# A change to a kernel

A Trainium2 kernel in raw Bass. Each change is traced through the code before it is run; then its result is given, and at the end why.

## The inputs

From the reference program:

~~~python
D_MODEL = 1024
BATCH = 1
SEQ = 256
DEPTH = 2
MLA_HEADS = 8
MLA_NOPE = 64
MLA_ROPE = 32
MLA_QK = MLA_NOPE + MLA_ROPE
MLA_V = 64
Q_LORA = 384
KV_LORA = 256
ROPE_THETA = 10000.0
Q_BLOCK = 128
MLA_WIDTH = MLA_HEADS * MLA_V
HG_HEADS = 4
HG_DK = 128
HG_DV = 128
HG_CHUNK = 32
HG_KW = HG_HEADS * HG_DK
HG_WIDTH = HG_HEADS * HG_DV
D_FF = -(-8 * D_MODEL // (3 * 256)) * 256
NORM_EPS = 1e-6
IN_SPLITS = (Q_LORA, KV_LORA, MLA_ROPE, HG_KW, HG_KW, HG_WIDTH, HG_WIDTH, D_MODEL, D_MODEL)
D_IN = sum(IN_SPLITS)
HEAD_DIM = 64
N_ATTN_HEADS = 8
N_KV_HEADS = 2
GQA_GROUP = N_ATTN_HEADS // N_KV_HEADS
ATTN_WIDTH = N_ATTN_HEADS * HEAD_DIM
KV_WIDTH = N_KV_HEADS * HEAD_DIM
ROPE_DIM = HEAD_DIM // 4
ROPE_THETA_2 = 500000.0
DILATED_PATTERNS = ((128, 1), (512, 4), (2048, 16))
ATTN_BLOCK = 128
SSM_HEAD_DIM = 64
SSM_HEADS = 16
SSM_INNER = SSM_HEADS * SSM_HEAD_DIM
SSM_GROUPS = 2
D_STATE = 128
CONV_WIDTH = 4
CHUNK = 128
CONV_CH = SSM_INNER + 2 * SSM_GROUPS * D_STATE
def setup_inputs(seed=0):
    out = dict(first_inputs(seed))
    for name, value in second_inputs(seed + 1).items():
        if name != "x":
            out[name + "_2"] = value
    return out
def setup_inputs(seed=0):
    import zlib
    import numpy as np
    out = dict(_drawn_inputs(seed))
    spreads = {}
    factors = {'mla_norm_cq': 8.0,
     'mla_norm_ckv': 8.0,
     'mla_q_norm': 8.0,
     'mla_k_norm': 8.0,
     'hg_out_norm': 3.833,
     'conv_b_2': 5.426,
     'ssm_norm_2': 14.013,
     'norm_ffn_2': 3.865,
     'final_norm_2': 8.146}
    for name, (base, spread) in spreads.items():
        noise = np.random.default_rng([zlib.crc32(name.encode()), seed]).standard_normal(out[name].shape)
        drawn = base * np.exp(spread * noise) if base else spread * noise
        out[name] = __import__('jax').numpy.asarray(drawn.astype(out[name].dtype))
    for name, factor in factors.items():
        out[name] = (out[name] * factor).astype(out[name].dtype)
    return out
~~~

## The kernel

This version passes the check below. Parts that the changes do not touch are left out, as marked.

~~~python
import math
from contextlib import ExitStack
import numpy as np
import concourse.bass as bass
from concourse import mybir
F32 = mybir.dt.float32
F32R = mybir.dt.float32r
I32 = mybir.dt.int32
U8 = mybir.dt.uint8
ALU = mybir.AluOpType
ACT = mybir.ActivationFunctionType
AX = mybir.AxisListType
P = 128
T = 256
NT = T // P
D = 1024
KD = D // P
DEPTH = 2
FF = 2816
FW = 256
FSTEPS = FF // FW
RING = 6
SLOT = 1024
QL, KVL, RA = 384, 256, 32
HA, NOPE, DQK, DV = 8, 64, 96, 64
HG, DK = 4, 128
# ... lines 27 to 30 left out
SH, SP, SI, SN = 16, 64, 1024, 128
# ... lines 32 to 36 left out
C_ID, C_TRI, C_BIASA, C_BIASB = 0, 128, 256, 640
C_COS, C_SIN, C_INV, C_END = 1024, 1056, 1088, 1096
G_CQ, G_CKV, G_QK, G_HG = 0, QL, QL + KVL, QL + KVL + 2 * DQK
G_SSM = 0
M_X, M_CQ, M_CKV, M_QK, M_HG, M_Y, M_H, RS = 0, 2, 4, 8, 40, 48, 50, 64
class Progress:
    def __init__(self, nc, ctx, name, table):
        self.sem = ctx.enter_context(nc.semaphore(name))
        self.table, self.old = table.setdefault(name, {}), dict(table.setdefault(name, {}))
        self.k, self.layer = 0, None
    def begin(self, layer):
        self.layer = layer
# ... lines 49 to 59 left out
    def at(self, layer, name):
        return self.sem, (self.old[layer, name] if self.old else 1)
    def now(self, layer):
        return self.sem, self.k
class Chunk:
    def __init__(self, name, weight, rows, col, ncols, nk, ktiles, stat, tile0, wide=False):
        self.name, self.weight, self.rows, self.col, self.ncols = name, weight, rows, col, ncols
# ... lines 67 to 108 left out
    halves, first, last = whole("pb1"), whole("wo0"), whole("wo1")
# ... lines 110 to 139 left out
        self.slot_no, self.turn, self.before, self.pair, self.pair_turn = {}, {}, {}, {}, {}
# ... lines 141 to 171 left out
CH_A, PLAN_A = plan_a()
CH_B, PLAN_B = plan_b()
ORD = (Order(CH_A, PLAN_A), Order(CH_B, PLAN_B))
# ... lines 175 to 187 left out
OPERANDS = (
# ... lines 189 to 201 left out
LOOK = RING - 1
LAYERS = [(block, l) for block in range(2) for l in range(DEPTH)]
# ... lines 204 to 213 left out
def build(nc, A, out, table):
    ctx = ExitStack()
    with ctx:
        def sb(name, shape, dt=F32):
            return ctx.enter_context(nc.sbuf_tensor(name, shape, dt))
        def sem(name):
            return ctx.enter_context(nc.semaphore(name))
# ... lines 221 to 228 left out
        gains = sb("gains", [P, D])
        gcol = sb("gcol", [P, 2, KD])
        gqk = sb("gqk", [P, 2])
        const = sb("const", [P, C_END])
        masks = sb("masks", [P, 8, P], U8)
        lbs = sb("lbs", [P, 2, HG])
        lbw = sb("lbw", [P, 16])
        lbc = sb("lbc", [P, 2, HG])
        small = sb("small", [P, 208])
        halves = sb("halves", [P, 2])
        epsilons = sb("epsilons", [P, 32])
        ssm = sb("ssm", [P, 352])
        rows = sb("rows", [P, P])
# ... lines 242 to 244 left out
        misc = [ctx.enter_context(nc.psum_tensor(f"misc{i}", [P, 512], F32)) for i in range(4)]
        ident = const[:, C_ID:C_ID + P]
        tri = const[:, C_TRI:C_TRI + P]
        stat = {"h": (h_hi, h_lo), "st": (st_hi, st_lo)}
        def carve(at, *shape):
            v = arena[:, at:at + int(np.prod(shape))]
            names = "abcd"[:len(shape)]
            if len(shape) == 1:
                return v
# ... lines 254 to 259 stand in the diff
        zm = carve(4096, NT, 672)
        X = carve(4096, 2, 1024)
        zq = carve(6144, NT, 512)
        zf = carve(7168, NT, 512)
        vh = carve(8192, NT, 512)
        sg = carve(9216, NT, 512)
        QK = carve(10240, NT, 16, DQK)
        hQ, hK, hP, hR = (carve(18432 + 1024 * i, 1024) for i in range(4))
        AT = carve(22528, HG, 3, P)
# ... lines 269 to 288 left out
        dt_u, dt_m, dt_v, dt_a = (ssm[:, 48 + 32 * i:80 + 32 * i] for i in range(4))
# ... lines 290 to 292 left out
        cosb, sinb, angs = ssm[:, 256:272], ssm[:, 272:288], ssm[:, 288:304]
        turns_, wrap = ssm[:, 304:320], ssm[:, 320:336]
        posf = ssm[:, 336:338]
        posi = sb("posi", [P, NT], I32)
        PE, AC, DV_, PO = (Progress(nc, ctx, n, table) for n in
# ... lines 298 to 311 stand in the diff
        def landed_at(g):
            return landed[g % RING], LANDINGS[g]
        def words(g):
            layer, s = SLOTS[g]
            return ORD[layer[0]].words(s)
        def previous(layer):
            n = LAYERS.index(layer)
# ... lines 319 to 344 stand in the diff
                        sp.dma_start(gqk[0:NOPE, i:i + 1], src.rearrange("a d -> d a"),
                                     allow_slow_non_contiguous=True).then_inc(par_in, 16)
                    for name, at, n in (("mla_norm_cq", G_CQ, QL), ("mla_norm_ckv", G_CKV, KVL), ("mla_q_norm", G_QK, DQK), ("mla_k_norm", G_QK + DQK, DQK), ("hg_out_norm", G_HG, DK)):
                        sp.dma_start(gains[:, at:at + n], row(name, l, n)).then_inc(par_in, 16)
                else:
                    sp.dma_start(gains[:, G_SSM:G_SSM + SI], row("ssm_norm_2", l, SI)).then_inc(par_in, 16)
                    for i, name in enumerate(("dt_bias_2", "a_log_2", "d_skip_2")):
# ... lines 352 to 358 stand in the diff
                block, l = layer
                suffix = "_2" if block else ""
                g = BASE[layer] + s
                freed(g)
                place = w_raw[:, g % RING, :]
                if kind == "gu":
                    dst = place.rearrange("p (k u n) -> p k u n", k=2, u=2)
                    for u, name in enumerate(("w_gate", "w_up")):
                        row0 = l * D + 2 * q * P
                        src = A[name + suffix][row0:row0 + 2 * P, i * FW:(i + 1) * FW]
                        sp.dma_start(dst[:, :, u, :], src.rearrange("(k p) n -> p k n", p=P))\
                            .then_inc(landed[g % RING], 16)
                else:
                    row0 = l * FF + i * FW + q * P
                    sp.dma_start(place, A["w_down" + suffix][row0:row0 + P, :]).then_inc(landed[g % RING], 16)
            def layer_loads(layer):
                block, l = layer
                o = ORD[block]
                for s, (name, i) in enumerate(o.slot_of):
# ... lines 378 to 380 left out
                    freed(g)
                    row0 = l * c.rows + k0 * P
# ... lines 383 to 388 stand in the diff
                        for q in range(4):
                            ffn_load(layer, s + q, "gu", i, q)
                        s += 4
                    if i >= 1:
                        for q in range(2):
                            ffn_load(layer, s + q, "dn", i - 1, q)
# ... lines 395 to 408 stand in the diff
        def _(pe):
            def product(dst, st, k, t, rhs_hi, rhs_lo, first, last):
                hi, lo = st
                cols = slice(t * P, (t + 1) * P)
# ... lines 413 to 419 stand in the diff
            def run_slot(layer, name, i):
                block = layer[0]
                o = ORD[block]
# ... lines 423 to 425 left out
                if i == 0:
                    for pr in ((0, 1) if c.wide else (o.pair[name],)):
                        n = o.pair_turn[name, pr]
                        if n == 0:
                            if previous(layer):
                                pe.wait_ge(*DV_.at(previous(layer), f"x_ffn{2 * pr + 1}"))
# ... lines 432 to 483 left out
            def weigh(layer, g):
# ... lines 485 to 495 left out
                mm.then_inc(*PE.mark(f"O{g}"))
            def shared(layer, name):
                block = layer[0]
# ... lines 499 to 506 stand in the diff
                            pe.wait_ge(*DV_.at(layer, f"wo{i // 2}.t{t}"))
                        elif previous(layer):
                            pe.wait_ge(*DV_.at(previous(layer), f"x_ffn{2 * (i // 2) + t}"))
                        for kk in range(2):
                            at, k = kk * T + t * P, 2 * i + kk
                            tr = pe.transpose(b[:, at:at + P], x[:, t, k * P:(k + 1) * P], ident)
                    tr.then_inc(*PE.mark(name))
# ... lines 514 to 531 left out
            def shared_a(layer, name, kind, i):
# ... lines 533 to 537 left out
                elif kind in ("hqT", "hfT"):
                    src = zq if kind == "hqT" else zf
# ... lines 540 to 547 left out
                elif kind.startswith("G") and name != "GX":
# ... lines 549 to 554 left out
                    for n, (hd, t) in enumerate((hd, t) for hd in (2 * pr, 2 * pr + 1) for t in range(NT)):
                        cols = slice(hd * T + t * P, hd * T + (t + 1) * P)
# ... lines 557 to 647 left out
            def feed_forward(layer):
# ... lines 649 to 716 left out
                for i in range(2, FSTEPS - 1):
                    gate_up(g, i, behind=f"f{i - 1}")
                    down(g + 4, i - 1)
                    turn(i)
                    g += 6
# ... lines 722 to 728 stand in the diff
                    if item[0] == "slot":
                        run_slot(layer, item[1], item[2])
                    elif item[1] in ("nT2", "nT3") and layer[0] == 1:
                        continue
                    elif item[1] not in ("mT2", "mT3") and (item[1] not in ("nT0", "nT1") or layer == LAYERS[0]):
# ... lines 734 to 736 left out
        def _(act):
            split = [0]
            def split_until(layer, n):
                n = min(BASE[layer] + n, TOTAL)
                for g in range(split[0], n):
                    act.wait_ge(*landed_at(g))
                    if g >= RING:
                        act.wait_ge(*PE.of("used", g - RING))
                    w = words(g)
                    act.activation(w_hi[:, g % RING, 0:w], w_raw[:, g % RING, 0:w], ACT.Copy)\
                        .then_inc(*AC.slot("hi", g))
                split[0] = max(split[0], n)
# ... lines 749 to 752 left out
            def wait_product(layer, name):
# ... lines 754 to 756 left out
                act.wait_ge(*PE.of("used", BASE[layer] + end - 1))
                pair = o.pair[name]
                return acc[2 * pair], acc[2 * pair + 1]
            def operand(layer, name):
                where, tile, n, scale = OPERANDS[layer[0]][name]
                b = wait_bank(layer, name)
                dst = stat[where][0][:, tile:tile + n, :].rearrange("p k t -> p (k t)")
# ... lines 764 to 770 stand in the diff
                else:
                    b = wait_bank(layer, name)
                for k in range(2):
                    act.activation(h_hi[:, 2 * i + k, :], b[:, k * T:(k + 1) * T], ACT.Copy,
                                   scale=gcol[:, kind == "mT", 2 * i + k:2 * i + k + 1])\
# ... lines 776 to 784 left out
            def softmax(layer, g, scale):
# ... lines 786 to 789 left out
                for i in range(n):
                    v = Sx[block][:, g % 2, i * keys:(i + 1) * keys]
                    c = (g % 4) * 4 + i
                    e = act.activation(v, v, ACT.Exp, scale=scale, bias=small[:, 144 + c:145 + c],
                                       accum_out=small[:, 160 + c:161 + c])
# ... lines 795 to 828 left out
            def copy_product(layer, name, dst, func=ACT.Copy, rms=None):
                banks = wait_product(layer, name)
                n = ORD[layer[0]].chunks[name].ncols
                for t in range(NT):
                    scale = 1.0 if rms is None else inv(layer, rms, t)
# ... lines 834 to 845 stand in the diff
                act.wait_ge(*AC.now(layer))
                for t in range(NT):
                    act.activation(sq[:, 0, 0:4, :].rearrange("p a b -> p (a b)"), zm[:, t, 0:QL], ACT.Square, scale=QL ** -0.5,
                                   accum_out=small[:, M_CQ + t:M_CQ + t + 1]).then_inc(*AC.mark())
                    act.activation(sq[:, 1, 0:4, 0:64], zm[:, t, QL:QL + KVL].rearrange("p (a b) -> p a b", a=4),
                                   ACT.Square, scale=KVL ** -0.5, accum_out=small[:, M_CKV + t:M_CKV + t + 1])\
                        .then_inc(*AC.mark("ms.c"))
                    act.wait_ge(*AC.now(layer))
# ... lines 854 to 883 left out
                for t in range(NT):
                    src = zm[:, t, QL + KVL:].rearrange("p (a d) -> p a d", a=1)
# ... lines 886 to 913 left out
                for t in range(NT):
                    b = wait_bank(layer, f"oH{t}")
                    for hd in range(HG):
                        c = M_HG + 4 * t + hd
                        act.activation(hdump[:, t, hd, :], b[:, hd * P:(hd + 1) * P], ACT.Square, scale=DK ** -0.5,
                                       accum_out=small[:, c:c + 1]).then_inc(*AC.mark(f"ms.h{t}"))
# ... lines 920 to 924 left out
                    norm_operand(layer, f"mT{i}")
                squares(layer, "mT")
# ... lines 927 to 932 stand in the diff
                squares(layer, "nT")
                split_until(layer, LOOK + 1)
                act.wait_ge(*PO.at(layer, "r.nT"))
                for i in range(3):
                    copy_product(layer, f"qkv{i}", lambda t: zqkv[:, t, 256 * i:256 * i + 256], rms="x")
                for i in range(5):
                    b = wait_bank(layer, f"qkT{i}")
                    act.activation(qkT[1][0:DB, 2 * i:2 * i + 2, :].rearrange("p h t -> p (h t)"), b[0:DB, :],
                                   ACT.Copy).then_inc(*AC.mark(f"qkT{i}"))
# ... lines 942 to 983 left out
                for i in range(4):
                    t, half = i // 2, i % 2
# ... lines 986 to 990 left out
                def group_squares(g):
                    act.wait_ge(*DV_.at(layer, f"ysz{g}"))
                    for t in range(NT):
                        c = M_HG + 2 * g + t
                        act.activation(zs[:, t, 512 * g:512 * g + 512], ys[:, t, 512 * g:512 * g + 512], ACT.Square,
                                       scale=(SI // 2) ** -0.5,
                                       accum_out=small[:, c:c + 1]).then_inc(*AC.mark(f"ms.s{g}"))
# ... lines 998 to 1020 left out
                operand(layer, "ssT3")
                for i in range(4):
# ... lines 1023 to 1028 stand in the diff
                if block == 1:
                    act.wait_ge(angles_in, 1)
                    act.activation(sinb, angs, ACT.Sin).then_inc(trig, 1)
                    act.activation(cosb, wrap, ACT.Sin).then_inc(trig, 1)
# ... lines 1033 to 1042 stand in the diff
            def split_until(layer, n):
                n = min(BASE[layer] + n, TOTAL)
                for g in range(split[0], n):
                    dve.wait_ge(*AC.of("hi", g))
                    w = words(g)
                    dve.tensor_tensor(w_lo[:, g % RING, 0:w], w_raw[:, g % RING, 0:w],
                                      w_hi[:, g % RING, 0:w].bitcast(F32), ALU.subtract)\
                        .then_inc(*DV_.slot("lo", g))
                split[0] = max(split[0], n)
# ... lines 1052 to 1055 left out
            def wait_product(layer, name):
# ... lines 1057 to 1059 left out
                dve.wait_ge(*PE.of("used", BASE[layer] + end - 1))
                pair = o.pair[name]
                return acc if o.chunks[name].wide else acc[2 * pair:2 * pair + 2]
            def operand(layer, name):
                where, tile, n, scale = OPERANDS[layer[0]][name]
                split_until(layer, ORD[layer[0]].before["misc", name] + LOOK)
                dve.wait_ge(*AC.at(layer, f"hi.{name}"))
                b = misc[ORD[layer[0]].turn[name] % 4]
                hi, lo = (s[:, tile:tile + n, :].rearrange("p k t -> p (k t)") for s in stat[where])
                dve.scalar_tensor_tensor(out=lo, in0=b[:, 0:n * T], scalar=scale, in1=hi.bitcast(F32),
# ... lines 1070 to 1076 stand in the diff
                    dve.scalar_tensor_tensor(out=h_lo[:, 2 * i + k, :], in0=b[:, k * T:(k + 1) * T],
                                             scalar=gcol[:, kind == "mT", 2 * i + k:2 * i + k + 1],
                                             in1=h_hi[:, 2 * i + k, :].bitcast(F32), op0=ALU.mult,
                                             op1=ALU.subtract).then_inc(*DV_.mark(name))
            def row_max(layer, g, scale):
                block = layer[0]
                b = wait_bank(layer, f"S{g}")
                if g >= 2:
                    dve.wait_ge(*PE.at(layer, f"PT{g - 2}"))
# ... lines 1086 to 1097 left out
            def weighed(layer, g):
# ... lines 1099 to 1105 left out
                dst = att[block][:, t, h0 * 64:(h0 + n) * 64].rearrange("p (h d) -> p h d", h=n)
# ... lines 1107 to 1109 left out
            def rotate(layer, x1, x2, cos, sin, scratch, name):
                a, b_, c, d = scratch
                for dst, u, v in ((a, x1, cos), (b_, x2, sin), (c, x1, sin), (d, x2, cos)):
                    dve.tensor_tensor(dst, u, v, ALU.mult).then_inc(*DV_.mark())
                dve.wait_ge(*DV_.now(layer))
                dve.tensor_tensor(x1, a, b_, ALU.subtract).then_inc(*DV_.mark())
                dve.tensor_tensor(x2, c, d, ALU.add).then_inc(*DV_.mark(name))
            def residual(layer, banks, names):
# ... lines 1118 to 1123 stand in the diff
                    split_until(layer, s_end + LOOK)
                    for t in range(NT):
                        dve.wait_ge(*AC.at(layer, f"f{i}.t{t}"))
                        b = acc[t] if i == 0 else misc[2 + t]
                        c = RS + M_Y + t
                        dve.scalar_tensor_tensor(out=f_act[:, t, :], in0=b[:, FW:2 * FW], scalar=small[:, c:c + 1],
# ... lines 1130 to 1142 left out
                turned(s + 10, 1)
                s += 10
                for i in range(2, FSTEPS):
# ... lines 1146 to 1153 stand in the diff
                    norm_operand(after, "nT0")
                    DV_.begin(layer)
                dve.wait_ge(*PE.at(layer, "x_tile"))
# ... lines 1157 to 1162 stand in the diff
                                  for v in (hQ, hK, hP, hR, X[:, i % 2, :]))
                if i >= 2:
                    dve.wait_ge(*PO.at(layer, f"D{i - 1}"))
                if i >= 3:
                    dve.wait_ge(*PE.at(layer, f"G{i - 2}_1"))
                dve.tensor_tensor(Y[:, :, 1, :], Q[:, :, 1, :], D1[:, :, 1, :], ALU.mult).then_inc(*DV_.mark())
                dve.tensor_tensor(Y[:, :, 0, :], K[:, :, 0, :], R[:, :, 0, :], ALU.mult).then_inc(*DV_.mark(f"X{i}"))
# ... lines 1170 to 1179 stand in the diff
                        v = zm[:, t, a:a + n]
                        dve.scalar_tensor_tensor(out=v, in0=v, scalar=small[:, RS + col + t:RS + col + t + 1],
                                                 in1=gains[:, g:g + n], op0=ALU.mult, op1=ALU.mult)\
# ... lines 1183 to 1188 stand in the diff
                    cols = slice(hd * T, (hd + 1) * T)
                    lb, om = lbs[:, l, hd:hd + 1], lbc[:, l, hd:hd + 1]
                    dve.tensor_scalar(hP[:, cols], hP[:, cols], om, lb, ALU.mult, ALU.add).then_inc(*DV_.mark())
                    dve.tensor_scalar(hK[:, cols], hK[:, cols], om, None, ALU.mult).then_inc(*DV_.mark())
                dve.memset(hR[:, :], 1.0).then_inc(*DV_.mark("X0"))
                split_until(layer, ORD[0].chunk_end("hg") + LOOK)
                for t in range(NT):
                    dve.wait_ge(*AC.at(layer, f"hg.t{t}"))
                    dve.scalar_tensor_tensor(out=sg[:, t, :], in0=sg[:, t, :], scalar=1.0, in1=zq[:, t, :],
                                             op0=ALU.add, op1=ALU.mult).then_inc(*DV_.mark(f"hg.t{t}"))
# ... lines 1199 to 1289 left out
                    residual(layer, [(i, t, banks[t]) for t in range(NT)], [f"wo{i}.t{t}" for t in range(NT)])
                for i in range(4):
                    norm_operand(layer, f"mT{i}")
# ... lines 1293 to 1298 stand in the diff
                dve.memset(xc[:, :, 0:TAPS - 1], 0.0).then_inc(*DV_.mark("pad"))
                b = wait_bank(layer, "cvT0")
# ... lines 1301 to 1303 left out
                split_until(layer, ORD[1].chunk_end("qkv2") + LOOK)
# ... lines 1305 to 1350 left out
                dve.tensor_tensor(dt_v, dt_u, dt_a, ALU.min).then_inc(*DV_.mark("dt_u"))
# ... lines 1352 to 1436 left out
            dve.memset(small[:, 192:208], -0.5).then_inc(exponent, 1)
            dve.memset(gqk[NOPE:DQK, :], 1.0).then_inc(chain, 1)
            dve.memset(rows[:, :], 0.0).then_inc(rows_0, 1)
# ... lines 1440 to 1499 stand in the diff
                pool.tensor_tensor(small[:, RS + col:RS + col + n], small[:, col:col + n],
                                   epsilons[:, 16 * eps:16 * eps + n], ALU.add).then_inc(*PO.mark())
                pool.wait_ge(*PO.now(layer))
                pool.tensor_tensor(small[:, RS + col:RS + col + n], small[:, RS + col:RS + col + n],
                                   small[:, 192:192 + n], ALU.pow).then_inc(*PO.mark(name))
# ... lines 1505 to 1540 left out
            def body_b(layer):
# ... lines 1542 to 1544 left out
                for i in range(4):
                    t, half = i // 2, i % 2
# ... lines 1547 to 1549 left out
                    pool.tensor_tensor(v, v, bc(dsk, [P, 8, SP]), ALU.mult).then_inc(*PO.mark("xsd"))
# ... lines 1551 to 1556 left out
            for block, body in enumerate((body_a, body_b)):
                for l in range(DEPTH):
                    PO.begin((block, l))
# ... lines 1560 to 1569 stand in the diff
    const[:, C_ID:C_ID + P] = np.eye(P)
    const[:, C_TRI:C_TRI + P] = k <= q
    rows, low = np.arange(P)[:, None], np.float32(-1e30)
    scale_b = float(DB) ** -0.5
    for tile, at, keys in ((0, 0, P), (1, P, T)):
        delta = (rows + tile * P) - np.arange(keys)[None, :]
# ... lines 1576 to 1581 left out
    ang = np.arange(T, dtype=np.float32)[:, None] * inv[None, :]
# ... lines 1583 to 1586 left out
    masks = np.zeros((P, 8, P), np.float32)
# ... lines 1588 to 1599 left out
def program(nc, arrays, table):
    A = {name: nc.dram_tensor(f"in_{name}", a.shape, mybir.dt.from_np(a.dtype), kind="ExternalInput").ap()
# ... lines 1602 to 1622 left out
~~~

## The check

Each version is built for the chip and then run in the instruction-level simulator with its race detector on. The run must end, and the outputs must be finite and agree with the reference within bounds. A version can fail by a data race, a semaphore race, a deadlock, NaN or inf, wrong values, a read of memory that it has not written, or a refusal by the build. The simulator fills memory that was never written with NaN and refuses most reads of bytes that still belong to an earlier tile.

## Change 1, to the kernel above

~~~diff
--- before.py
+++ after.py
@@ -254,6 +254,7 @@
             return v.rearrange(f"p ({' '.join(names)}) -> p {' '.join(names)}",
                                **{c: s for c, s in zip(names[1:], shape[1:])})
         hrow = carve(0, NT, D)
+        xdump = carve(2048, NT, D)
         f_silu = carve(4096, NT, FW)
         f_act = carve(4608, NT, FW)
         gate = carve(0, NT, 2048)
@@ -298,14 +299,18 @@
                            ("tensor_steps", "scalar_steps", "vector_steps", "gpsimd_steps"))
         by = {"act": AC, "dve": DV_}
         x_in, c_in, lb_in, pos_in = sem("x_loaded"), sem("const_loaded"), sem("lb_loaded"), sem("positions_loaded")
-        par_in = sem("params_loaded")
+        ident_in, norms_in, par_in = sem("identity_loaded"), sem("norm_gains_loaded"), sem("params_loaded")
         landed = [sem(f"weights_landed{r}") for r in range(RING)]
         fin_in, out_done = sem("final_gain_loaded"), sem("out_stored")
         chain, exponent = sem("prologue_chain"), sem("minus_half_ready")
         lb_T, shifted, lb_exp, trig = sem("lb_turned"), sem("exponents_ready"), sem("lb_exponentials"), sem("trig_ready")
         rows_0, angles_in = sem("rows_cleared"), sem("angles_ready")
-        fin_ms, fin_r, fin_rows = sem("final_squares"), sem("final_inverse"), sem("final_rows")
-        PARS = (9 * 16, 8 * 16)
+        fin_ms, fin_r, fin_gain = sem("final_squares"), sem("final_inverse"), sem("final_gains_applied")
+        fin_sum = sem("final_sums")
+        fin_rows = [sem(f"final_rows{t}") for t in range(NT)]
+        PARS = (7 * 16, 6 * 16)
+        def norms_at(layer):
+            return norms_in, 32 * (LAYERS.index(layer) + 1)
         def par_at(layer):
             block, l = layer
             return par_in, l * PARS[block] + (DEPTH * PARS[0] if block else 0) + PARS[block]
@@ -319,26 +324,26 @@
             return LAYERS[n - 1] if n else None
         def bc(ap, shape):
             return ap.to_broadcast(shape)
+        def norm_gains(queue, layer):
+            block, l = layer
+            for i, name in enumerate(("norm_mix", "norm_ffn")):
+                src = A[name + ("_2" if block else "")][l:l + 1, :]
+                queue.dma_start(gcol[:, i, :], src.rearrange("a (k p) -> p (a k)", p=P),
+                                allow_slow_non_contiguous=True).then_inc(norms_in, 16)
         block_ = ctx.enter_context(nc.Block())
         @block_.sync
         def _(sp):
-            sp.dma_start(x[:, :, :], A["x"].rearrange("(t p) d -> p t d", p=P)).then_inc(x_in, 16)
-            sp.dma_start(const[:, :], A["const"]).then_inc(c_in, 16)
-            sp.dma_start(carve(0, 8, P), A["masks"]).then_inc(c_in, 16)
-            sp.wait_ge(rows_0, 1)
-            sp.dma_start(rows[0:8, :], A["hg_lb_logits"].rearrange("l (h k) -> (l h) k", k=DK)).then_inc(lb_in, 16)
-            sp.dma_start(posi[:, :], A["positions_2"].rearrange("(t p) -> p t", p=P),
-                         allow_slow_non_contiguous=True).then_inc(pos_in, 16)
+            def x_half(half):
+                cols = slice(half * 512, half * 512 + 512)
+                sp.dma_start(x[:, :, cols], A["x"][:, cols].rearrange("(t p) d -> p t d", p=P)).then_inc(x_in, 16)
             def row(name, l, n):
                 return A[name][l:l + 1, :].to_broadcast([P, n])
             def params(layer):
                 block, l = layer
                 if previous(layer):
                     sp.wait_ge(*DV_.at(previous(layer), "f0"))
-                for i, name in enumerate(("norm_mix", "norm_ffn")):
-                    src = A[name + ("_2" if block else "")][l:l + 1, :]
-                    sp.dma_start(gcol[:, i, :], src.rearrange("a (k p) -> p (a k)", p=P),
-                                 allow_slow_non_contiguous=True).then_inc(par_in, 16)
+                if previous(layer):
+                    norm_gains(sp, layer)
                 if block == 0:
                     for i, name in enumerate(("mla_q_norm", "mla_k_norm")):
                         src = A[name][l:l + 1, 0:NOPE]
@@ -352,7 +357,15 @@
                         sp.dma_start(prm[:, 16 * i:16 * i + 16], row(name, l, SH)).then_inc(par_in, 16)
                     sp.dma_start(rows[0:48, :], A["conv_w_2"][l * 48:l * 48 + 48, :]).then_inc(par_in, 16)
                     sp.dma_start(rows[48:60, :], A["conv_b_2"][l * 12:l * 12 + 12, :]).then_inc(par_in, 16)
+            def others():
+                params(LAYERS[0])
+                sp.dma_start(carve(2048, 8, P), A["masks"]).then_inc(c_in, 16)
+                sp.dma_start(const[:, C_TRI:], A["const"][:, C_TRI:]).then_inc(c_in, 16)
+                sp.dma_start(posi[:, :], A["positions_2"].rearrange("(t p) -> p t", p=P),
+                             allow_slow_non_contiguous=True).then_inc(pos_in, 16)
             def freed(g):
+                if g == RING:
+                    others()
                 if g >= RING:
                     sp.wait_ge(*DV_.of("lo", g - RING))
             def ffn_load(layer, s, kind, i, q):
@@ -383,6 +396,8 @@
                     src = A[c.weight][row0:row0 + nk * P, c.col:c.col + c.ncols]
                     dst = w_raw[:, g % RING, 0:nk * c.ncols].rearrange("p (k n) -> p k n", k=nk)
                     sp.dma_start(dst, src.rearrange("(k p) n -> p k n", p=P)).then_inc(landed[g % RING], 16)
+                    if g == 0:
+                        x_half(1)
                 s = o.ffn0
                 for i in range(FSTEPS + 1):
                     if i < FSTEPS:
@@ -395,14 +410,14 @@
                         s += 2
                     if i == 4 and layer != LAYERS[-1]:
                         params(LAYERS[LAYERS.index(layer) + 1])
-            params(LAYERS[0])
+            x_half(0)
             for layer in LAYERS:
                 layer_loads(layer)
             sp.wait_ge(*DV_.at(LAYERS[-1], "f0"))
             sp.dma_start(gains[:, 0:D], A["final_norm_2"].rearrange("(a n) -> a n", a=1).to_broadcast([P, D]))\
                 .then_inc(fin_in, 16)
             for t in range(NT):
-                sp.wait_ge(fin_rows, t + 1)
+                sp.wait_ge(fin_rows[t], 2)
                 sp.dma_start(out[t * P:(t + 1) * P, :], hrow[:, t, :]).then_inc(out_done, 16)
             sp.wait_ge(out_done, 16 * NT)
         @block_.tensor
@@ -413,7 +428,7 @@
                 pe.matmul(dst, hi[:, k, cols], rhs_hi, start=first, stop=False)
                 pe.matmul(dst, hi[:, k, cols], rhs_lo, start=False, stop=False)
                 return pe.matmul(dst, lo[:, k, cols], rhs_hi, start=False, stop=last)
-            pe.wait_ge(c_in, 32)
+            pe.wait_ge(ident_in, 16)
             pe.wait_ge(lb_in, 16)
             pe.wait_ge(rows_0, 1)
             pe.transpose(misc[3][:, 0:P], rows[:, :], ident).then_inc(lb_T, 1)
@@ -499,8 +514,10 @@
                 kind, num = name.rstrip("0123456789"), name[len(name.rstrip("0123456789")):]
                 i = int(num) if num else 0
                 if kind in ("nT", "mT"):
-                    if kind == "nT":
-                        pe.wait_ge(x_in, 16)
+                    if layer == LAYERS[0] and kind == "nT":
+                        pe.wait_ge(x_in, 16 if i < 2 else 32)
+                        if i == 3:
+                            pe.wait_ge(shifted, 1)
                     b = misc[ORD[block].turn[name] % 4]
                     for t in range(NT):
                         if kind == "mT":
@@ -722,7 +739,6 @@
                 gate_up(g, FSTEPS - 1, behind=f"f{FSTEPS - 2}")
                 down(g + 4, FSTEPS - 2, between=FSTEPS - 1)
                 last_down(g + 6)
-            pe.wait_ge(shifted, 1)
             for layer in LAYERS:
                 PE.begin(layer)
                 for item in ORD[layer[0]].plan:
@@ -764,7 +780,11 @@
                 act.activation(dst, b[:, 0:n * T], ACT.Copy, scale=scale).then_inc(*AC.mark(f"hi.{name}"))
             def norm_operand(layer, name):
                 kind, i = name[:2], int(name[2])
-                if kind == "nT" and i < 2:
+                if layer == LAYERS[0] and kind == "nT":
+                    split_until(layer, (1, 1, 2, 3)[i])
+                    act.wait_ge(*PE.at(layer, name))
+                    b = misc[ORD[layer[0]].turn[name] % 4]
+                elif kind == "nT" and i < 2:
                     split_until(layer, 3)
                     act.wait_ge(*PE.at(layer, name))
                     b = misc[ORD[layer[0]].turn[name] % 4]
@@ -834,12 +854,15 @@
                     act.activation(dst(t), banks[t][:, 0:n], func, scale=scale).then_inc(*AC.mark(f"{name}.t{t}"))
             def body_a(layer):
                 sc = float(DQK) ** -0.5
-                act.wait_ge(x_in, 16)
-                act.wait_ge(*par_at(layer))
+                act.wait_ge(*norms_at(layer))
                 for i in range(4):
                     norm_operand(layer, f"nT{i}")
+                if layer == LAYERS[0]:
+                    split_until(layer, 4)
+                    act.wait_ge(x_in, 32)
                 squares(layer, "nT")
                 split_until(layer, LOOK + 1)
+                act.wait_ge(*par_at(layer))
                 act.wait_ge(*PO.at(layer, "r.nT"))
                 for i in range(2):
                     copy_product(layer, f"mla{i}", lambda t: zm[:, t, 336 * i:336 * i + 336], rms="x")
@@ -927,6 +950,7 @@
                 feed_forward(layer)
             def body_b(layer):
                 sc = float(DB) ** -0.5
+                act.wait_ge(*norms_at(layer))
                 act.wait_ge(*par_at(layer))
                 for i in range(4):
                     norm_operand(layer, f"nT{i}")
@@ -1023,6 +1047,10 @@
                     norm_operand(layer, f"mT{i}")
                 squares(layer, "mT")
                 feed_forward(layer)
+            norm_gains(act, LAYERS[0])
+            act.dma_start(ident, A["const"][:, C_ID:C_ID + P]).then_inc(ident_in, 16)
+            act.wait_ge(rows_0, 1)
+            act.dma_start(rows[0:8, :], A["hg_lb_logits"].rearrange("l (h k) -> (l h) k", k=DK)).then_inc(lb_in, 16)
             act.wait_ge(shifted, 1)
             act.activation(lbw[:, 0:8], lbw[:, 0:8], ACT.Exp).then_inc(lb_exp, 1)
             for block, body in enumerate((body_a, body_b)):
@@ -1033,10 +1061,18 @@
                 for l in range(DEPTH):
                     AC.begin((block, l))
                     body((block, l))
+            for half in range(2):
+                for t in range(NT):
+                    v = slice(half * 512, half * 512 + 512)
+                    c = 2 * t + half
+                    act.wait_ge(*DV_.at(LAYERS[-1], f"x_ffn{2 * half + t}"))
+                    act.activation(xdump[:, t, v], x[:, t, v], ACT.Square, scale=D ** -0.5,
+                                   accum_out=small[:, c:c + 1]).then_inc(fin_ms, 1)
             for t in range(NT):
-                act.wait_ge(*DV_.at(LAYERS[-1], f"x_ffn{2 + t}"))
-                act.activation(hrow[:, t, :], x[:, t, :], ACT.Square, scale=D ** -0.5, accum_out=small[:, t:t + 1])\
-                    .then_inc(fin_ms, 1)
+                act.wait_ge(fin_r, 2 * t + 2)
+                act.wait_ge(fin_gain, t + 1)
+                act.activation(hrow[:, t, 0:512], hrow[:, t, 0:512], ACT.Copy, scale=small[:, RS + t:RS + t + 1])\
+                    .then_inc(fin_rows[t], 1)
         @block_.vector
         def _(dve):
             split = [0]
@@ -1070,7 +1106,10 @@
                                          op0=ALU.mult, op1=ALU.subtract).then_inc(*DV_.mark(name))
             def norm_operand(layer, name):
                 kind, i = name[:2], int(name[2])
-                split_until(layer, 3 if kind == "nT" and i < 2 else ORD[layer[0]].before["misc", name] + LOOK)
+                if layer == LAYERS[0] and kind == "nT":
+                    split_until(layer, (1, 1, 2, 3)[i])
+                else:
+                    split_until(layer, 3 if kind == "nT" and i < 2 else ORD[layer[0]].before["misc", name] + LOOK)
                 b = misc[ORD[layer[0]].turn[name] % 4]
                 dve.wait_ge(*AC.at(layer, f"hi.{name}"))
                 for k in range(2):
@@ -1118,6 +1157,51 @@
                 for (half, t, b), name in zip(banks, names):
                     v = x[:, t, half * 512:half * 512 + 512]
                     dve.tensor_tensor(v, v, b[:, :], ALU.add).then_inc(*DV_.mark(name))
+            n = [3]
+            def link(ins):
+                ins.then_inc(chain, 1)
+                n[0] += 1
+                dve.wait_ge(chain, n[0])
+            def final_gain(t, half):
+                v = slice(half * 512, half * 512 + 512)
+                dve.tensor_tensor(hrow[:, t, v], x[:, t, v], gains[:, v], ALU.mult).then_inc(fin_gain, 1)
+            def lower_bounds():
+                dve.wait_ge(lb_exp, 1)
+                link(dve.tensor_tensor(lbw[:, 8:12], lbw[:, 0:4], lbw[:, 4:8], ALU.add))
+                link(dve.reciprocal(lbw[:, 8:12], lbw[:, 8:12]))
+                link(dve.tensor_tensor(lbw[:, 0:4], lbw[:, 0:4], lbw[:, 8:12], ALU.mult))
+                link(dve.tensor_tensor(lbw[:, 4:8], lbw[:, 4:8], lbw[:, 8:12], ALU.mult))
+                link(dve.tensor_tensor(lbs[:, 0, :], lbw[:, 0:4], lbw[:, 0:4], ALU.subtract))
+                link(dve.tensor_tensor(lbw[:, 12:16], lbw[:, 0:4], lbw[:, 4:8], ALU.add))
+                link(dve.tensor_tensor(lbw[:, 12:16], lbw[:, 12:16], lbw[:, 0:4], ALU.subtract))
+                link(dve.tensor_scalar(lbs[:, 1, :], lbw[:, 12:16], 0.0, None, ALU.max))
+                link(dve.tensor_scalar(lbc[:, :, :], lbs[:, :, :], -1.0, 1.0, ALU.mult, ALU.add))
+                dve.wait_ge(c_in, 32)
+                link(dve.tensor_copy(masks[:, :, :], carve(2048, 8, P)))
+            def rope_angles():
+                dve.wait_ge(pos_in, 16)
+                link(dve.tensor_copy(posf, posi[:, :]))
+                for t in range(NT):
+                    link(dve.tensor_scalar(dt_u[:, 8 * t:8 * t + 8], const[:, C_INV:C_INV + 8], posf[:, t:t + 1], None,
+                                           ALU.mult))
+                ang = dt_u[:, 0:16]
+                magic = 1.5 * 2.0 ** 23
+                tau_parts = (6.28125, 0.0019350051879882812, 3.019916050561733e-07)
+                for dst, quarter in ((angs, 0.0), (wrap, 0.25)):
+                    link(dve.tensor_scalar(turns_, ang, 1.0 / (2.0 * math.pi), quarter, ALU.mult, ALU.add))
+                    link(dve.tensor_scalar(turns_, turns_, magic, None, ALU.add))
+                    link(dve.tensor_scalar(turns_, turns_, -magic, None, ALU.add))
+                    link(dve.tensor_copy(dst, ang))
+                    for part in tau_parts:
+                        link(dve.scalar_tensor_tensor(out=dst, in0=turns_, scalar=-part, in1=dst, op0=ALU.mult,
+                                                      op1=ALU.add))
+                    if quarter:
+                        link(dve.tensor_scalar(dst, dst, math.pi / 2, None, ALU.add))
+                    last = dve.tensor_scalar(dst, dst, 3.1415925, -3.1415925, ALU.min, ALU.max)
+                    if quarter:
+                        last.then_inc(angles_in, 1)
+                    else:
+                        link(last)
             def feed_forward(layer):
                 o = ORD[layer[0]]
                 def gated(s_end, i):
@@ -1146,8 +1230,15 @@
                     gated(s + 4, i)
                     turned(s + 6, i)
                     s += 6
+                    if layer == LAYERS[0] and i == 5:
+                        rope_angles()
                 dve.wait_ge(*PE.at(layer, "x_half"))
                 residual(layer, [(0, t, acc[t]) for t in range(NT)], ["x_ffn0", "x_ffn1"])
+                if layer == LAYERS[-1]:
+                    dve.wait_ge(fin_in, 16)
+                    dve.wait_ge(*DV_.now(layer))
+                    for t in range(NT):
+                        final_gain(t, 0)
                 if layer != LAYERS[-1]:
                     after = LAYERS[LAYERS.index(layer) + 1]
                     DV_.begin(after)
@@ -1157,6 +1248,10 @@
                 residual(layer, [(1, 0, acc[2])], ["x_ffn2"])
                 dve.wait_ge(*PE.of("used", BASE[layer] + o.slots - 1))
                 residual(layer, [(1, 1, acc[3])], ["x_ffn3"])
+                if layer == LAYERS[-1]:
+                    dve.wait_ge(*DV_.now(layer))
+                    for t in range(NT):
+                        final_gain(t, 1)
             def level(layer, i):
                 h = 1 << (i - 1)
                 Q, K, D1, R, Y = (v.rearrange("p (b u h) -> p b u h", u=2, h=h)
@@ -1170,10 +1265,11 @@
             def body_a(layer):
                 sc = float(DQK) ** -0.5
                 l = layer[1]
-                dve.wait_ge(*par_at(layer))
+                dve.wait_ge(*norms_at(layer))
                 for i in range(0 if layer == LAYERS[0] else 1, 4):
                     norm_operand(layer, f"nT{i}")
                 split_until(layer, ORD[0].chunk_end("mla1") + LOOK)
+                dve.wait_ge(*par_at(layer))
                 dve.wait_ge(*PO.at(layer, "r.c"))
                 for t in range(NT):
                     for col, a, n, g in ((M_CQ, 0, QL, G_CQ), (M_CKV, QL, KVL, G_CKV)):
@@ -1183,6 +1279,8 @@
                             .then_inc(*DV_.mark("cnorm"))
                 for i in range(3):
                     operand(layer, f"cT{i}")
+                if layer == LAYERS[0]:
+                    lower_bounds()
                 split_until(layer, ORD[0].before["misc", "hfT1"] + LOOK)
                 dve.wait_ge(*AC.at(layer, "hfT1"))
                 for hd in range(HG):
@@ -1293,6 +1391,7 @@
                 feed_forward(layer)
             def body_b(layer):
                 sc = float(DB) ** -0.5
+                dve.wait_ge(*norms_at(layer))
                 dve.wait_ge(*par_at(layer))
                 for i in range(1, 4):
                     norm_operand(layer, f"nT{i}")
@@ -1440,60 +1539,19 @@
             dve.memset(halves[:, :], 0.5).then_inc(rows_0, 1)
             dve.memset(epsilons[:, 0:16], EPS_A).then_inc(chain, 1)
             dve.memset(epsilons[:, 16:32], EPS_B).then_inc(chain, 1)
-            dve.wait_ge(c_in, 32)
-            n = [3]
-            def link(ins):
-                ins.then_inc(chain, 1)
-                n[0] += 1
-                dve.wait_ge(chain, n[0])
-            link(dve.tensor_copy(masks[:, :, :], carve(0, 8, P)))
             dve.wait_ge(lb_T, 1)
             link(dve.tensor_copy(lbw[:, 0:8], misc[3][:, 0:8]))
             link(dve.tensor_tensor(lbw[:, 8:12], lbw[:, 0:4], lbw[:, 4:8], ALU.max))
             link(dve.tensor_tensor(lbw[:, 0:4], lbw[:, 0:4], lbw[:, 8:12], ALU.subtract))
             dve.tensor_tensor(lbw[:, 4:8], lbw[:, 4:8], lbw[:, 8:12], ALU.subtract).then_inc(shifted, 1)
-            dve.wait_ge(pos_in, 16)
-            link(dve.tensor_copy(posf, posi[:, :]))
-            for t in range(NT):
-                link(dve.tensor_scalar(dt_u[:, 8 * t:8 * t + 8], const[:, C_INV:C_INV + 8], posf[:, t:t + 1], None,
-                                       ALU.mult))
-            ang = dt_u[:, 0:16]
-            magic = 1.5 * 2.0 ** 23
-            tau_parts = (6.28125, 0.0019350051879882812, 3.019916050561733e-07)
-            for dst, quarter in ((angs, 0.0), (wrap, 0.25)):
-                link(dve.tensor_scalar(turns_, ang, 1.0 / (2.0 * math.pi), quarter, ALU.mult, ALU.add))
-                link(dve.tensor_scalar(turns_, turns_, magic, None, ALU.add))
-                link(dve.tensor_scalar(turns_, turns_, -magic, None, ALU.add))
-                link(dve.tensor_copy(dst, ang))
-                for part in tau_parts:
-                    link(dve.scalar_tensor_tensor(out=dst, in0=turns_, scalar=-part, in1=dst, op0=ALU.mult,
-                                                  op1=ALU.add))
-                if quarter:
-                    link(dve.tensor_scalar(dst, dst, math.pi / 2, None, ALU.add))
-                last = dve.tensor_scalar(dst, dst, 3.1415925, -3.1415925, ALU.min, ALU.max)
-                if quarter:
-                    last.then_inc(angles_in, 1)
-                else:
-                    link(last)
-            dve.wait_ge(lb_exp, 1)
-            link(dve.tensor_tensor(lbw[:, 8:12], lbw[:, 0:4], lbw[:, 4:8], ALU.add))
-            link(dve.reciprocal(lbw[:, 8:12], lbw[:, 8:12]))
-            link(dve.tensor_tensor(lbw[:, 0:4], lbw[:, 0:4], lbw[:, 8:12], ALU.mult))
-            link(dve.tensor_tensor(lbw[:, 4:8], lbw[:, 4:8], lbw[:, 8:12], ALU.mult))
-            link(dve.tensor_tensor(lbs[:, 0, :], lbw[:, 0:4], lbw[:, 0:4], ALU.subtract))
-            link(dve.tensor_tensor(lbw[:, 12:16], lbw[:, 0:4], lbw[:, 4:8], ALU.add))
-            link(dve.tensor_tensor(lbw[:, 12:16], lbw[:, 12:16], lbw[:, 0:4], ALU.subtract))
-            link(dve.tensor_scalar(lbs[:, 1, :], lbw[:, 12:16], 0.0, None, ALU.max))
-            link(dve.tensor_scalar(lbc[:, :, :], lbs[:, :, :], -1.0, 1.0, ALU.mult, ALU.add))
             for block, body in enumerate((body_a, body_b)):
                 for l in range(DEPTH):
                     DV_.begin((block, l))
                     body((block, l))
-            dve.wait_ge(fin_in, 16)
             for t in range(NT):
                 dve.wait_ge(fin_r, 2 * t + 2)
-                dve.scalar_tensor_tensor(out=hrow[:, t, :], in0=x[:, t, :], scalar=small[:, RS + t:RS + t + 1],
-                                         in1=gains[:, 0:D], op0=ALU.mult, op1=ALU.mult).then_inc(fin_rows, 1)
+                dve.tensor_scalar(hrow[:, t, 512:D], hrow[:, t, 512:D], small[:, RS + t:RS + t + 1], None, ALU.mult)\
+                    .then_inc(fin_rows[t], 1)
         @block_.gpsimd
         def _(pool):
             def inverse_rms(layer, col, n, name, eps):
@@ -1560,10 +1618,13 @@
                     body((block, l))
             for t in range(NT):
                 r = small[:, RS + t:RS + t + 1]
-                pool.wait_ge(fin_ms, t + 1)
-                pool.tensor_tensor(r, small[:, t:t + 1], epsilons[:, 16:17], ALU.add).then_inc(fin_r, 1)
-                pool.wait_ge(fin_r, 2 * t + 1)
-                pool.tensor_tensor(r, r, small[:, 192:193], ALU.pow).then_inc(fin_r, 1)
+                pool.wait_ge(fin_ms, 3 + t)
+                pool.tensor_tensor(r, small[:, 2 * t:2 * t + 1], small[:, 2 * t + 1:2 * t + 2], ALU.add)\
+                    .then_inc(fin_sum, 1)
+                pool.wait_ge(fin_sum, 2 * t + 1)
+                pool.tensor_tensor(r, r, epsilons[:, 16:17], ALU.add).then_inc(fin_sum, 1)
+                pool.wait_ge(fin_sum, 2 * t + 2)
+                pool.tensor_tensor(r, r, small[:, 192:193], ALU.pow).then_inc(fin_r, 2)
 def constants():
     q, k = np.arange(P)[None, :], np.arange(P)[:, None]
     const = np.zeros((P, C_END), np.float32)
~~~

### Trace

1. Hunks in order.
- `xdump` is carved over arena columns 2048..4095, and `hrow` stays at 0..2047.
- New semaphores are `ident_in`, `norms_in`, `fin_gain`, `fin_sum` and the list `fin_rows[t]`. `PARS` becomes 112 and 96.
- `norm_gains` loads `gcol` and increments `norms_in` by 32 per layer.
- The sync queue loads x as two halves on `x_in`. `others()` issues params, masks (arena 2048..3071), const from C_TRI on, and positions at g == 6.
- PE waits on `ident_in`. For the first layer's nT it waits `x_in` 16 or 32, and `shifted` at i == 3.
- The ACT and DVE `norm_operand` split fewer weight slots in the first layer. Bodies wait `norms_at`.
- The ACT queue issues gcol, identity and lb-row loads. ACT takes the final squares by half and scales the first half of each output row.
- DVE gets `lower_bounds`, `rope_angles` and `final_gain` as functions called later. Its final step scales only columns 512..1023.
- Pool sums two squares, adds epsilon and takes the power.

2. Parameter counts. Block 0 formerly had 2 gcol + 2 gqk + 5 gains = 9 DMAs, and without gcol 7, matching `7 * 16`. Block 1 loses two of 8 and gets 6. `norms_at` gives 32, 64, 96, 128. The layer 1 gcol loads sit behind `DV_.at(previous(layer), "f0")`, which DVE reaches only after its own wait for 32, so increments from two layers do not mix. Those counts agree.

3. Startup progress. Does moving `params(LAYERS[0])` behind six weight loads block anything? Slots 0..5 load without a wait. At g = 6, `if g == RING: others()` runs before the wait on `lo` 0, so every load in it is issued. ACT waits `par_at` only after `split_until(layer, LOOK + 1)`, six slots. No cycle appears in the printed lines.

4. Identity and lb rows. The ACT queue loads `const[:, 0:128]` into `ident`, and PE waits for 16 before its transpose. `rows` is cleared before `rows_0` reaches 1, and the ACT queue waits for that before writing rows 0..7. PE then waits `lb_in`. The two const loads cover 0..127 and 128..1095, disjoint.

5. x loads. Which bytes does `pe.wait_ge(x_in, 16 if i < 2 else 32)` cover? nT0 and nT1 read k = 0..3, columns 0..511, the first half. The queue runs `x_half(0)` (+16 on `x_in`), then the slot 0 weight DMA, then at `if g == 0: x_half(1)` (+16 on the same `x_in`). No wait stands between them, since `freed(0)` waits only for g >= 6. Both halves are in flight together.

6. Can 16 be reached by the wrong increments? The Trainium skill's DMA page states that each participating engine posts its own +1, that completion is not FIFO per issuing engine, and that two DMAs in flight on one semaphore let a partial threshold pass before the first has landed. With 16 engines, nine increments of the first half plus seven of the second meet the wait while seven shares of the first are missing. PE's transpose for nT0 then reads x partitions not yet written. PE's other earlier waits (`ident_in`, `lb_in`, `rows_0`) concern other DMAs or DVE's memsets, so none closes this. The former code had one x DMA and a wait for its full 16. Here the threshold 16 of 32 is ambiguous, a semaphore race by construction. nT2 and nT3 wait for 32, the total, as ACT does before `squares`.

7. Bank 3 and the lb values. The lb transpose writes misc[3]. The former global wait on `shifted` is now taken only at nT3. If nT3 has turn 3, nT0..nT2 use banks 0..2. The turn table is left out, but four consecutive names fit that. `shifted` follows DVE's reads of misc[3].

8. Masks and lower bounds. `lower_bounds` waits `c_in` 32 before its copy from arena 2048, and `lb_exp` before reading lbw. It runs after the cT operands and before hP/hK are scaled with `lbs` and `lbc`. Whether the region 2048..3071 is otherwise used in early block A lies in omitted lines. The chain counter begins at 3 from the three DVE memsets on `chain`, so each link waits for its own increment.

9. Rope angles. They run in layer 0 at i == 5. ACT reads `angs` and `wrap` for block 1 after `angles_in`. Positions are waited through `pos_in`. The chain values stay in program order.

10. Final squares. `fin_ms` is incremented by ACT in the order (half 0, t0), (half 0, t1), (half 1, t0), (half 1, t1), so the wait for 3 + t has both squares of tile t. Pool's three steps wait `fin_sum` 1, 2 and then 3, 4. `fin_r` gains 2 per tile, matching `2 * t + 2`. `fin_rows[t]` receives one increment from ACT and one from DVE, and sync waits for both. `small` columns 0..3 are long free by then.

11. Final scaling. ACT reads `hrow[:, t, 0:512]` after `fin_gain` >= t + 1, which covers the half 0 product. DVE's `hrow[:, t, 512:D]` is written by `final_gain(t, 1)`, then read in place by `dve.tensor_scalar` after only `dve.wait_ge(fin_r, 2 * t + 2)`. Does `fin_r` imply the product finished? Its chain runs pool, `fin_ms`, ACT, `x_ffn2` or `x_ffn3`, and those marks precede `final_gain(t, 1)`. Nobody waits for `fin_gain` 3 or 4. The Trainium skill's VectorE page says the DRAIN does not make a same-engine read-after-write safe. This is a second fault, an unordered read of `hrow` at the very end.

12. Weighing. Step 6 is met at the first transposes of x, before any layer work. Step 11 stands in the last instructions. Both follow from the printed waits, and neither has a closing line. The earlier one should be reported first: `x_in` at 16 can be met by increments of either x DMA. The data race on `hrow` is the runner-up, should the detector treat DMAs of one queue as ordered.

Verdict before the run: it fails with a semaphore race (chance of passing: 17 in 100).

### Result

The version failed with a semaphore race.

~~~text
SemaphoreRace: PE (I-1220) waits for semaphore $104 x_loaded >= 16, which can be met by SP (I-52) (incremented it to 16) and also by SP (I-54) (incremented it to 32): on hardware the wait may pass after either.
~~~

## Trying a fix

Steps 5 and 6 found it: PE's `x_loaded >= 16` can be met by SP's I-52 or I-54, the two `x_half` loads sharing `x_in`. Each half needs its own semaphore. Step 11's unordered `hrow` read is mended too, by a DVE wait for all `2 * NT` `fin_gain` increments.

~~~diff
--- before.py
+++ after.py
@@ -299,5 +299,6 @@
                            ("tensor_steps", "scalar_steps", "vector_steps", "gpsimd_steps"))
         by = {"act": AC, "dve": DV_}
-        x_in, c_in, lb_in, pos_in = sem("x_loaded"), sem("const_loaded"), sem("lb_loaded"), sem("positions_loaded")
+        x_in = [sem(f"x_loaded{half}") for half in range(2)]
+        c_in, lb_in, pos_in = sem("const_loaded"), sem("lb_loaded"), sem("positions_loaded")
         ident_in, norms_in, par_in = sem("identity_loaded"), sem("norm_gains_loaded"), sem("params_loaded")
         landed = [sem(f"weights_landed{r}") for r in range(RING)]
@@ -336,5 +337,6 @@
             def x_half(half):
                 cols = slice(half * 512, half * 512 + 512)
-                sp.dma_start(x[:, :, cols], A["x"][:, cols].rearrange("(t p) d -> p t d", p=P)).then_inc(x_in, 16)
+                sp.dma_start(x[:, :, cols], A["x"][:, cols].rearrange("(t p) d -> p t d", p=P))\
+                    .then_inc(x_in[half], 16)
             def row(name, l, n):
                 return A[name][l:l + 1, :].to_broadcast([P, n])
@@ -516,5 +518,5 @@
                 if kind in ("nT", "mT"):
                     if layer == LAYERS[0] and kind == "nT":
-                        pe.wait_ge(x_in, 16 if i < 2 else 32)
+                        pe.wait_ge(x_in[i // 2], 16)
                         if i == 3:
                             pe.wait_ge(shifted, 1)
@@ -860,5 +862,6 @@
                 if layer == LAYERS[0]:
                     split_until(layer, 4)
-                    act.wait_ge(x_in, 32)
+                    for half in range(2):
+                        act.wait_ge(x_in[half], 16)
                 squares(layer, "nT")
                 split_until(layer, LOOK + 1)
@@ -1549,4 +1552,5 @@
                     DV_.begin((block, l))
                     body((block, l))
+            dve.wait_ge(fin_gain, 2 * NT)
             for t in range(NT):
                 dve.wait_ge(fin_r, 2 * t + 2)
~~~

Each x semaphore now gets one increment of 16, so a wait for 16 names one load: PE takes index 0 for nT0 and nT1 and index 1 for nT2 and nT3, and ACT takes both before its squares. `fin_gain` reaches 4 before the last DVE scaling, so that wait ends. One semaphore is added. The main risk is a second fault in left-out lines, such as another user of arena 2048..3071 or of `x_in`. Chance of passing: 77 in 100.

The patched version passed the check.

The run confirms that the patched version passes the check, on the simulator only, as it was not run on a chip. The patch cures the x fault: each wait of 16 now needs all increments of one load, and both halves stay in flight. The `fin_gain` hunk was not tested alone. Its wait for `2 * NT` holds tile 0's scaling until tile 1's product is done too, slightly more order than needed; 3 + t would do.

## Why change 1 failed

The Trainium skill's DMA page gives the rule: up to 16 engines finish a DMA independently, so two DMAs in flight on one semaphore can fill a partial threshold before the first has landed. PE's transpose would then read stale x, so a chip is exposed too (not run). The kernel before change 1 was protected by a single x DMA of 16 and waits for 16.

The trace in hindsight. The decision came at step 5, which found both halves in flight on one semaphore, and step 6, which counted nine plus seven. Recounted: `PARS` 112 and 96, `norms_in` 32 to 128, the `chain` start of 3, and `fin_ms` 3 + t. The closing doubt in step 12, whether the detector treats one queue's DMAs as ordered, is settled by the message for the increments of these two x loads on one semaphore: it does not. Step 11's second fault, the in-place scale of `hrow[:, t, 512:D]` without a wait on `fin_gain`, is not named by the message (not run alone); the patched version closes it with `dve.wait_ge(fin_gain, 2 * NT)`. Step 7 assumed the left-out turn table, and step 8 left the arena use open; the patched version keeps both arrangements and passes.

To carry over. When one load is split into several DMAs that keep one semaphore, check every wait below the final total: unless the DMAs that it counts are waited for before the next is issued, a partial threshold does not say which one landed.
